# A change to a kernel

A Trainium2 kernel in Tile. Each change is traced through the code before it is run; then its result is given, and at the end why.

## The inputs

From the reference program:

~~~python
D_MODEL = 2048
BATCH = 1
SEQ = 256
DEPTH = 1
DEC_BATCH = 8
DEC_SEQ = 8
PAST_LEN = 1024
PAGE_SIZE = 128
D_CONV = D_MODEL // 2
CONV_WIDTH = 3
HEAD_DIM = 64
N_HEADS = (D_MODEL // 2) // HEAD_DIM
N_KV_HEADS = N_HEADS // 4
GROUP = N_HEADS // N_KV_HEADS
D_ATTN = N_HEADS * HEAD_DIM
D_KV = N_KV_HEADS * HEAD_DIM
WINDOW = 128
NUM_BUCKETS = 32
MAX_DISTANCE = 128
D_FF = -(-8 * D_MODEL // (3 * 256)) * 256
EPS = 1e-6
SPLIT_SIZES = (D_CONV, D_CONV, D_CONV, D_ATTN, D_KV, D_KV, D_MODEL, D_MODEL)
D_IN_PROJ = 3 * D_CONV + D_ATTN + 2 * D_KV + 2 * D_MODEL
kernel_name = 'hybrid_shortconv_swa_sink_decoder_step'
_drawn_inputs = setup_inputs
def setup_inputs(seed: int = 0) -> dict:
    key = jax.random.key(seed)
    ks = jax.random.split(key, 20)
    f32 = jnp.float32
    wc = min(WINDOW, PAST_LEN)
    def nrm(k, shape, scale):
        return jax.random.normal(k, shape, f32) * scale
    return {
        'x_prompt': nrm(ks[0], (BATCH, SEQ, D_MODEL), 1.0),
        'x_sample': nrm(ks[1], (DEC_BATCH, DEC_SEQ, D_MODEL), 1.0),
        'cache_k': nrm(ks[2], (DEPTH, DEC_BATCH, wc, N_KV_HEADS, HEAD_DIM), 1.0),
        'cache_v': nrm(ks[3], (DEPTH, DEC_BATCH, wc, N_KV_HEADS, HEAD_DIM), 1.0),
        'state_conv': nrm(ks[4], (DEPTH, DEC_BATCH, CONV_WIDTH - 1, D_CONV), 1.0),
        'rel_bias': nrm(ks[5], (NUM_BUCKETS, N_HEADS), 0.5),
        'w_in': nrm(ks[6], (DEPTH, D_MODEL, D_IN_PROJ), D_MODEL ** -0.5),
        'w_conv': nrm(ks[7], (DEPTH, CONV_WIDTH, D_CONV), CONV_WIDTH ** -0.5),
        'w_conv_out': nrm(ks[8], (DEPTH, D_CONV, D_MODEL), D_CONV ** -0.5),
        'sinks': nrm(ks[9], (DEPTH, N_HEADS), 0.5),
        'w_attn_out': nrm(ks[10], (DEPTH, D_ATTN, D_MODEL), D_ATTN ** -0.5),
        'w_o': nrm(ks[11], (DEPTH, D_MODEL, D_MODEL), D_MODEL ** -0.5),
        'g_mix': 1.0 + nrm(ks[12], (DEPTH, D_MODEL), 0.02),
        'g_ffn': 1.0 + nrm(ks[13], (DEPTH, D_MODEL), 0.02),
        'w_gate': nrm(ks[14], (DEPTH, D_MODEL, D_FF), D_MODEL ** -0.5),
        'w_up': nrm(ks[15], (DEPTH, D_MODEL, D_FF), D_MODEL ** -0.5),
        'w_down': nrm(ks[16], (DEPTH, D_FF, D_MODEL), D_FF ** -0.5),
        'g_final': 1.0 + nrm(ks[17], (D_MODEL,), 0.02),
    }
def setup_inputs(seed=0):
    import zlib
    import numpy as np
    out = dict(_drawn_inputs(seed))
    spreads = {}
    factors = {'sinks': 8.0, 'g_ffn': 4.149, 'g_final': 2.825}
    for name, (base, spread) in spreads.items():
        noise = np.random.default_rng([zlib.crc32(name.encode()), seed]).standard_normal(out[name].shape)
        drawn = base * np.exp(spread * noise) if base else spread * noise
        out[name] = __import__('jax').numpy.asarray(drawn.astype(out[name].dtype))
    for name, factor in factors.items():
        out[name] = (out[name] * factor).astype(out[name].dtype)
    return out
~~~

## The kernel

This version passes the check below. Parts that the changes do not touch are left out, as marked.

~~~python
import math
from contextlib import ExitStack
import concourse.bass as bass
import concourse.tile as tile
from concourse import mybir
from concourse._compat import with_exitstack
F32 = mybir.dt.float32
F32R = mybir.dt.float32r
AF = mybir.ActivationFunctionType
ALU = mybir.AluOpType
AX = mybir.AxisListType
PSUM = bass.MemoryType.PSUM
D = 2048
TP, NB, TS = 256, 8, 8
T = TP + NB * TS
DC = 1024
NH, NKV, HD, GRP = 16, 4, 64, 4
DKV = NKV * HD
WIN = 128
NBK = 32
FF = 5632
EPS = 1e-6
NEG = -1.0e30
P = 128
KC = D // P
CW = 256
KT = 4
O_B, O_C, O_H, O_Q = 0, DC, 2 * DC, 3 * DC
O_GC = O_Q + NH * HD
O_GA = O_GC + D
EL = 384
VX = 16 + KC * T
LAG = 3
VW = 16
E0 = D - 512
TR = T - P
NS = 5
JS = T // NS
NP = 8
JT = T // NP
JR = P // NP
JM = 2 * JT - JR
XB = [1] * 4 + [2] * 6
LEAD_X, LEAD_C, LEAD_A, LEAD_M, LEAD_F, LEAD_L = 16, 8, 8, 24, 40, 48
TOK = [(0, 128), (128, 128), (256, 64)]
@with_exitstack
def hybrid_layer(ctx: ExitStack, tc: tile.TileContext, a: dict, o: list):
# ... lines 48 to 52 left out
    cst = ctx.enter_context(tc.tile_pool(name="cst", bufs=1))
    wp = ctx.enter_context(tc.tile_pool(name="wp", bufs=3))
    wk = ctx.enter_context(tc.tile_pool(name="wk", bufs=2))
    acc = ctx.enter_context(tc.tile_pool(name="acc", bufs=4, space=PSUM))
    aux_p = ExitStack()
    aux = [aux_p.enter_context(tc.tile_pool(name="aux", bufs=4, space=PSUM))]
    dr = ctx.enter_context(tc.tile_pool(name="dr", bufs=1, space=bass.MemoryType.DRAM))
    def ps_acc(name):
        return acc.tile([P, 512], F32, tag="acc", name=name)
    def ps_aux(name):
        return aux[0].tile([P, 512], F32, tag="aux", name=name)
    uid = [0]
    def u(s):
        uid[0] += 1
        return f"{s}_{uid[0]}"
    def after(*marks):
        es = ExitStack()
        for m in marks:
            es.enter_context(tc.issue_after(m.ins))
        return es
    UL = TP + 2 + NB * (TS + 2)
    def tmp(tag, name):
        return wk.tile([P, UL], F32, tag=tag, name=u(name))
    def raw_tile():
        return wp.tile([P, KT, CW], F32, tag="wraw", name=u("wraw"), bufs=4)
    def placed(ap):
        return ap.rearrange("p (s j) -> p s j", s=NP)
    def turns(ap):
        return ap.rearrange("p s (i b) -> p i s b", b=4)
    def fives(ap):
        return ap.rearrange("p (s j) -> p s j", s=NS)
    def rows_in(flat, lead, step, at):
        def row(k):
            return fives(flat[:, lead:lead + NS * step])[:, :, at(k):at(k) + JS]
        return row
    def row_tiles(pool, names, n, lead, tags=None):
        step = n * JS + 16
        size = -(-(lead + NS * step) // JS) * JS
        tiles = [pool.tile([P, size], F32R, tag=t, name=n_) for n_, t in zip(names, tags or names)]
        return [rows_in(t, lead, step, lambda k: k * JS) for t in tiles]
    def part_tiles():
        hi = wp.tile([P, KT, CW], F32R, tag="whi", name=u("whi"), bufs=3)
        lo = wp.tile([P, KT, CW], F32R, tag="wlo", name=u("wlo"), bufs=3)
        return hi, lo
    def split_to(hi, lo, src):
        last["hi"] = nc.scalar.activation(hi, src, AF.Copy)
        last["lo"] = nc.vector.tensor_sub(lo, src, hi.bitcast(F32))
    def load_cols(w, k0, n, c0, behind=()):
        raw = raw_tile()
        mark["load"] = nc.sync.dma_start(raw[:, :n, :], w[c0 // CW, :, k0:k0 + n, :])
        hi, lo = part_tiles()
        with after(*behind):
            split_to(hi[:, :n, :], lo[:, :n, :], raw[:, :n, :])
        return hi, lo
    mark = {}
    side_work = [None]
    pending = []
    last = {}
    def tick():
        if side_work[0] is not None:
            with after(*last.values()):
                next(side_work[0], None)
    def passes(order, end):
        seq, low = [], []
        for k, c in order:
            if end and low and low[-1][1] != c:
                seq, low = seq + low, []
            seq += [(k, c, 0), (k, c, 1)]
            low.append((k, c, 2))
            if len(low) > LAG:
                seq.append(low.pop(0))
        return seq + low
    def product(load, nk, xh, xl, name, tiles=None, loaded=None):
        ps = [ps_acc(u(name)) for _ in range(2)]
        k0 = 0
        for n in tiles or [min(KT, nk - k) for k in range(0, nk, KT)]:
            hi, lo = load(k0, n)
            if loaded:
                loaded()
            order = [(k, c) for k in range(n) for c in range(2)]
            if k0 + n == nk:
                order.sort(key=lambda kc: kc[1])
            for k, c, i in passes(order, k0 + n == nk):
                kc = k0 + k
                w, x = ((hi, xh), (hi, xl), (lo, xh))[i]
                last["mm"] = nc.tensor.matmul(
                    turns(fives(ps[c][:, :T])), w[:, k, c * P:(c + 1) * P], turns(x(kc)),
                    start=(kc == 0 and i == 0), stop=(kc == nk - 1 and i == 2),
                )
            k0 += n
            while pending:
                with after(last["lo"], last["mm"]):
                    pending.pop(0)()
            tick()
        return ps
    def two_parts(src, tags=("ta", "tb")):
        n = src.shape[-1]
        hi, lo = (wk.tile([P, UL], F32R, tag=t, name=u("part"))[:, :n] for t in tags)
        nc.scalar.activation(hi, src, AF.Copy)
        nc.vector.tensor_sub(lo, src, hi.bitcast(F32))
        return hi, lo
    def over_partitions(out, parts):
        for i, x in enumerate(parts):
            nc.tensor.matmul(out, ones_r, x, start=i == 0, stop=i == 1)
    def flip(ap):
        *rest, (step, n) = ap.ap
        return bass.AP(ap.tensor, ap.offset + (n - 1) * step, [*rest, (-step, n)])
    ident = cst.tile([P, P], F32, name="ident")
    ones = cst.tile([P, 1], F32, name="ones")
    ones_r = cst.tile([P, P], F32R, name="ones_r")
    nc.vector.memset(ones, 1.0)
    nc.vector.tensor_copy(ones_r, ones.to_broadcast([P, P]))
    st_sb = cst.tile([P, 8, 2 * NB], F32, name="st_sb")
    sink_bc = cst.tile([P, NH], F32, name="sink_bc")
    nsink = cst.tile([P, NH], F32, name="nsink")
    sink_s = cst.tile([P, 1], F32, name="sink_s")
    bias_s = cst.tile([P, WIN + TS], F32, name="bias_s")
    blk = cst.tile([64, NB], F32, name="blk")
    rb = cst.tile([P, T], F32, name="rb")
    rbsq = cst.tile([P, T], F32, name="rbsq")
    rbq = cst.tile([P, T], F32, name="rbq")
    def rstd_of(ss, shape, name, pool, out=None):
        v = pool.tile(shape, F32, tag=f"rs_v{shape[1]}", name=u(name))
        nc.vector.tensor_scalar(v, ss, 1.0 / D, EPS, op0=ALU.mult, op1=ALU.add)
        return inv_root(v, shape, name, pool, out)
    def inv_root(v, shape, name, pool, out=None):
        s = pool.tile(shape, F32, tag=f"rs_s{shape[1]}", name=u(name))
        r = pool.tile(shape, F32, tag=f"rs_r{shape[1]}", name=u(name))
        last["root"] = nc.scalar.activation(s, v, AF.Sqrt)
        nc.vector.reciprocal(r, s)
        nc.vector.scalar_tensor_tensor(s, r, -0.5, r, op0=ALU.mult, op1=ALU.mult)
        nc.vector.tensor_mul(s, s, v)
        out = r if out is None else out
        last["inv"] = nc.vector.scalar_tensor_tensor(out, s, 1.5, r, op0=ALU.add, op1=ALU.mult)
        return out
    def sum_root(ss, shape, name, pool):
        v, s, r = (pool.tile(shape, F32, name=name + x) for x in "vsr")
        nc.scalar.activation(s, ss, AF.Sqrt, bias=eps, scale=1.0 / D)
        nc.scalar.activation(v, ss, AF.Identity, bias=eps, scale=1.0 / D)
        nc.vector.reciprocal(r, s)
        nc.vector.scalar_tensor_tensor(s, r, -0.5, r, op0=ALU.mult, op1=ALU.mult)
        nc.vector.tensor_mul(s, s, v)
        nc.vector.scalar_tensor_tensor(r, s, 1.5, r, op0=ALU.add, op1=ALU.mult)
        return r
    xp = ctx.enter_context(tc.tile_pool(name="xp", bufs=1))
    xh, xl = row_tiles(xp, ("xh_t", "xl_t"), KC, LEAD_X, ("xh", "xl"))
    xv = xp.tile([P, VX + 56], F32, name="xv")
    g_mix, g_ffn, wcv, g_fin = xv[:, 0:VW], xv[:, VX:VX + 16], xv[:, VX + 16:VX + 40], xv[:, VX + 40:]
    hT = xv[:, VW:VX].rearrange("p (k t) -> p k t", k=KC)
    e_scr = dr.tile([NH, EL], F32, name="e_scr")
    def in_pair(c0, name, **kw):
        return product(lambda k0, n: load_cols(w_in, k0, n, c0), KC, xh, xl, name, **kw)
    zp = ExitStack()
    zz = zp.enter_context(tc.tile_pool(name="zz", bufs=1, side="right"))
    qs = zz.tile([P, 2, NB, GRP * TS], F32, name="qs")
    kT = zz.tile([P, 2, T], F32, name="kT")
    vT = zz.tile([P, 2, T], F32, name="vT")
    vn = [zz.tile([P, DKV], F32, name=f"vn{t}") for t in range(3)]
    xacc = zz.tile([P, T], F32, name="xacc")
    rel = zz.tile([NBK, NH], F32, name="rel")
    oh = zz.tile([NBK, WIN], F32, name="oh")
    rel_r = zz.tile([NBK, 2, NH], F32R, name="rel_r")
    oh_r = zz.tile([NBK, WIN], F32R, name="oh_r")
    sp = ExitStack()
    st = sp.enter_context(tc.tile_pool(name="st", bufs=1))
    def x_load(i, eng=nc.sync):
        c0, c1 = (VW + sum(XB[:j]) * T if 0 < j < len(XB) else j and VX + 56 for j in (i, i + 1))
        return eng.dma_start(xv[:, c0:c1], a["x_v"][:, c0:c1])
    x_load(0)
    first_w = wp.tile([P, KT // 2, 2 * DKV], F32, tag="wraw", name="first_w", bufs=4)
    nc.scalar.dma_start(first_w[:, 0, 0:CW], w_kv[0, :, 0, 0:CW])
    nc.sync.dma_start(first_w[:, 0, CW:], w_kv[0, :, 0, CW:])
    behind = x_load(1, nc.scalar)
    first_root = st.tile([P, 1], F32, name="first_root")
    nc.gpsimd.memset(ident, 0.0)
    nc.gpsimd.affine_select(
        out=ident, in_=ident, compare_op=ALU.not_equal, fill=1.0, base=0, pattern=[[-1, P]],
        channel_multiplier=1,
    )
    wm = ps_aux("wm")
    one = lambda n: nc.const_aps.tensor(1.0, [P, n], mybir.dt.bfloat16)
    for n in [CW] * 15 + [P] * 7:
        nc.tensor.matmul(wm[:, :n], one(P), one(n), start=True, stop=True)
    def x_prep(kc):
        if kc == 0:
            m1 = nc.vector.tensor_scalar(xh(kc), fives(hT[:, kc, :]), g_mix[:, kc:kc + 1], None, op0=ALU.mult)
        else:
            m1 = nc.scalar.activation(xh(kc), fives(hT[:, kc, :]), AF.Copy, scale=g_mix[:, kc:kc + 1])
        m2 = nc.vector.scalar_tensor_tensor(
            xl(kc), fives(hT[:, kc, :]), g_mix[:, kc:kc + 1], xh(kc).bitcast(F32),
            op0=ALU.mult, op1=ALU.subtract,
        )
        mark[kc] = (m1, m2)
    CK = 2 * DKV
    def load_kv(k0, n):
        raw = first_w if k0 == 0 else wp.tile([P, KT // 2, CK], F32, tag="wraw", name=u("wraw"), bufs=4)
        if k0 == 0:
            with after(behind):
                nc.scalar.activation(first_root, ones, AF.Sqrt)
        else:
            nc.sync.dma_start(raw[:, :n, :], w_kv[0, :, k0:k0 + n, :])
        hi = wp.tile([P, KT // 2, CK], F32R, tag="whi", name=u("whi"), bufs=3)
        lo = wp.tile([P, KT // 2, CK], F32R, tag="wlo", name=u("wlo"), bufs=3)
        with after(*mark[k0]):
            if k0 == 0:
                for c0, c1 in ((0, P), (P, CW), (CW, CK)):
                    last["hi"] = nc.scalar.activation(hi[:, 0, c0:c1], raw[:, 0, c0:c1], AF.Copy)
                last["lo"] = nc.vector.tensor_sub(lo[:, 0, :], raw[:, 0, :], hi[:, 0, :].bitcast(F32))
            elif k0 == 4:
                for k in range(n):
                    split_to(hi[:, k, :], lo[:, k, :], raw[:, k, :])
            else:
                split_to(hi[:, :n, :], lo[:, :n, :], raw[:, :n, :])
        return hi, lo
    def kv_product(tiles, x_after):
        ps = [ps_acc(u("kv")) for _ in range(4)]
        k0 = 0
        x_prep(0)
        for i, n in enumerate(tiles):
            hi, lo = load_kv(k0, n)
            if i == 0:
                x_prep(1)
            for b in x_after.get(i, ()):
                x_load(b)
            order = [(k, c) for k in range(n) for c in range(4)]
            if k0 + n == KC:
                order.sort(key=lambda kc: kc[1])
            seq = passes(order, k0 + n == KC)
            if i == 0:
                seq.sort(key=lambda kcm: kcm[2])
            for k, c, m in seq:
                kc = k0 + k
                if k0 and (k, c, m) == (0, 3 if n > 1 else 1, 0) and k0 + n < KC:
                    for kk in range(tiles[i + 1]):
                        x_prep(k0 + n + kk)
                    tick()
                w, x = ((hi, xh), (hi, xl), (lo, xh))[m]
                last["mm"] = nc.tensor.matmul(
                    turns(fives(ps[c][:, :T])), w[:, k, c * P:(c + 1) * P], turns(x(kc)),
                    start=(kc == 0 and m == 0), stop=(kc == KC - 1 and m == 2),
                )
            k0 += n
            if i == 0:
                tick()
        return ps
    sk = a["sinks"]
    gate = st.tile([P, 1], F32, name="gate")
    def small_loads():
        behind = nc.gpsimd.tensor_copy(gate, xh(7)[:, 0, 0:1].bitcast(F32))
        with after(behind):
            nc.gpsimd.dma_start(rel, a["rel_bias"])
            nc.gpsimd.dma_start(oh, a["c_onehot"])
            nc.gpsimd.dma_start(sink_bc, sk[0].partition_broadcast(P))
            nc.gpsimd.dma_start(sink_s, bass.AP(sk.tensor, sk.offset, [[1, NH], [0, TS], [1, 1]]))
            nc.gpsimd.dma_start(st_sb, a["state_t"])
            nc.gpsimd.dma_start(blk, a["c_block"])
    def squares(*chunks):
        for k in chunks:
            t = tmp("t" + "abcd"[k % 4], "sq")[:, :T] if k else xacc
            nc.scalar.activation(t, hT[:, k, :], AF.Square)
            if k:
                nc.vector.tensor_add(xacc, xacc, t)
    def start_rest():
        yield
        squares(0)
        yield
        squares(1)
        yield
        squares(2)
        yield
        squares(3)
        for k in range(4, 12, 2):
            yield
            if k == 6:
# ... lines 327 to 339 left out
        def tile(shape, dtype, tag, name):
            return tmp({"v": "tb", "s": "tc", "r": "td"}[tag[3]], name)[:, :shape[1]]
    def first_norm():
        squares(12, 13, 14, 15)
        nc.vector.tensor_scalar(nsink, sink_bc, -1.0, None, op0=ALU.mult)
        e_sb = pr.tile([P, 2, 2 * WIN], F32, tag="w", name="e_sb", bufs=1).rearrange("p g k -> p (g k)")[:NH, :EL]
# ... lines 346 to 369 left out
    yy = yp.enter_context(tc.tile_pool(name="yy", bufs=1))
    cv_h, cv_l = row_tiles(yy, ("cv_h", "cv_l"), 8, LEAD_C)
    at_row = 2 * NS * JS + JS
    at_t = yy.tile([P, LEAD_A + 8 * at_row + 16], F32R, name="at_t")
    def at_rows(part):
        return [rows_in(at_t, LEAD_A + ch * at_row, 2 * JS + 16, lambda _: part * JS)(0) for ch in range(8)]
    at_h, at_l = (rows.__getitem__ for rows in (at_rows(0), at_rows(1)))
    g18 = yy.tile([P, 8, 2 + 2 * NB], F32, name="g18")
    pr_p = ExitStack()
    pr = pr_p.enter_context(tc.tile_pool(name="pr", bufs=1, side="right"))
    k2 = pr.tile([P, NKV, 2, TP], F32R, name="k2")
    k2h, k2l = k2[:, :, 0], k2[:, :, 1]
    sides = pr.tile([P, 2, WIN], F32, name="sides")
# ... lines 383 to 388 left out
    def q2(ch, par):
        o = LEAD_A + ch * at_row + par * TP
        return at_t[:, o:o + TP]
    def kv_natural(t):
# ... lines 393 to 400 left out
        if t > 0:
            kn = pr.tile([P, 4, WIN], F32, tag="s", name=u("kn"), bufs=3).rearrange("p g k -> p (g k)")[:, :DKV]
# ... lines 403 to 411 left out
    def cache_shift():
        for b in range(0, NB, 2):
            for dst, src in ((nk_s, a["cache_k"]), (nv_s, a["cache_v"])):
                with after(mark["load"]):
                    nc.sync.dma_start(
                        dst[0, b:b + 2, 0:WIN - TS].rearrange("b t h d -> t b (h d)"),
                        src[0, b:b + 2, TS:WIN].rearrange("b t h d -> t b (h d)"),
                    )
                yield
    def bias_load(kv, gp):
        bias = pr.tile([P, 2, 2 * WIN], F32, tag="bias", name=u("bias"), bufs=2)
        nc.gpsimd.dma_start(
            bias,
            bass.AP(
                e_scr.tensor, e_scr.offset + (kv * GRP + gp * 2) * EL, [[1, P], [EL, 2], [1, 2 * WIN]]
            ),
        )
        return bias
    def prompt_scores(kv, gp, bias):
        j, par = kv // 2, kv % 2
        s = pr.tile([P, 4, WIN], F32, tag="s", name=u("s"), bufs=3)
# ... lines 433 to 443 left out
        w = pr.tile([P, 2, 2 * WIN], F32, tag="w", name=u("w"), bufs=1)
        nc.vector.tensor_add(w, ps1.rearrange("p (g k) -> p g k", g=2), flip(bias))
        nc.vector.tensor_max(s[:, 2:4], w[:, :, 0:WIN], w[:, :, WIN:2 * WIN])
        p0 = ps0.rearrange("p (g two k) -> p g two k", g=2, two=2)
        nc.vector.tensor_add(s[:, 0:2], p0[:, :, 0], flip(bias[:, :, 0:WIN]))
        nc.vector.tensor_add(s[:, 0:2], p0[:, :, 1], s[:, 0:2])
        return s
    def prompt_softmax(kv, gp, s):
        h0 = kv * GRP + gp * 2
        mx = wk.tile([P, 2, 2], F32, tag="mx", name=u("mx"))
        den = wk.tile([P, 2, 2], F32, tag="den", name=u("den"))
        es = wk.tile([P, 2, 2], F32, tag="es", name=u("es"))
# ... lines 456 to 461 left out
        for n in range(4):
            b, g = n // 2, n % 2
            nc.scalar.activation(
                s[:, n], s[:, n], AF.Exp, bias=mx[:, b, g:g + 1], accum_out=den[:, b, g:g + 1]
            )
        nc.scalar.activation(es, es, AF.Exp)
        return den, es
    def prompt_norm(s, den, es):
        nc.vector.tensor_add(den, den, es)
        nc.vector.reciprocal(den, den)
        for n in range(4):
            nc.vector.tensor_scalar(s[:, n], s[:, n], den[:, n // 2, n % 2:n % 2 + 1], None, op0=ALU.mult)
    def prompt_pt(s):
        pt = pr.tile([P, 3, 2 * WIN], F32, tag="pT", name=u("pT"), bufs=4)
# ... lines 476 to 500 left out
    def two_to(dh, dl, src):
        nc.scalar.activation(dh, src, AF.Copy)
        nc.vector.tensor_sub(dl, src, dh.bitcast(F32))
    def prompt_attention():
        units = [(j * 2 + par, gp) for j in range(2) for gp in range(2) for par in range(2)]
        bias, sc, sm, pts = {}, {}, {}, {}
        bias[0] = bias_load(*units[0])
        for i in range(len(units) + 3):
            if i < len(units):
                if i + 1 < len(units):
                    bias[i + 1] = bias_load(*units[i + 1])
                sc[i] = prompt_scores(*units[i], bias.pop(i))
                yield
                sm[i] = prompt_softmax(*units[i], sc[i])
# ... lines 515 to 526 left out
    def sample_attention(sm):
        kf = sm.tile([P, NB, 2, W2], F32, name="kf")
        for h in range(0, NB, 2):
            nc.gpsimd.dma_start(kf[:, h:h + 2, :, 0:WIN], a["cache_kt"][:, h:h + 2])
        s = sm.tile([P, NB, W2], F32, name="s_s")
# ... lines 532 to 555 left out
        def vals(b):
            cv = sm.tile([P, DKV], F32, tag="ckv", name=u("cv"), bufs=8)
            nc.gpsimd.dma_start(cv, a["cache_v"][0, b].rearrange("t h d -> t (h d)"))
            return cv
        cvs = {b: vals(b) for b in range(NB)}
        mx = wk.tile([P, NB], F32, tag="smx", name="smx")
        den = wk.tile([P, NB], F32, tag="sden", name="sden")
        es = wk.tile([P, NB], F32, tag="ses", name="ses")
# ... lines 564 to 567 left out
        for b in range(NB):
            nc.scalar.activation(
                s[:, b, :], s[:, b, :], AF.Exp, bias=mx[:, b:b + 1], accum_out=den[:, b:b + 1]
            )
        nc.scalar.activation(es, es, AF.Exp)
        yield
        nc.vector.tensor_add(den, den, es)
        nc.vector.reciprocal(den, den)
        for b in range(NB):
            nc.vector.tensor_scalar(s[:, b, :], s[:, b, :], den[:, b:b + 1], None, op0=ALU.mult)
        pn = sm.tile([P, NB, TS], F32, name="pnew")
        nc.vector.tensor_copy(pn, s[:, :, WIN:W2])
        yield
        ptw = sm.tile([P, NB * P], F32, name="ptw")
# ... lines 582 to 588 left out
        pns = sm.tile([64, P], F32, name="pns")
        nc.vector.tensor_copy(pns, pp[:64, 0:P])
        ptn = sm.tile([64, NB, P], F32, name="ptn")
# ... lines 592 to 623 left out
    def keys_twice():
        for kv in range(NKV):
            j, r0 = kv // 2, kv % 2 * 64
            src = kT[r0:r0 + 64, j, 0:TP]
            for o0 in (r0, 64 - r0):
                nc.scalar.activation(k2h[o0:o0 + 64, kv, :], src, AF.Copy)
            for o0 in (r0, 64 - r0):
                nc.vector.tensor_sub(k2l[o0:o0 + 64, kv, :], src, k2h[r0:r0 + 64, kv, :].bitcast(F32))
            yield
    def kv_work():
        yield from first_norm()
        for t in range(3):
            kv_natural(t)
        yield
        yield from keys_twice()
    def attention():
        yield from prompt_attention()
        pr_p.close()
        with tc.tile_pool(name="sm", bufs=1, side="right") as sm:
            yield from sample_attention(sm)
# ... lines 644 to 663 left out
    for cp in range(4):
# ... lines 665 to 672 left out
        for c in range(2):
# ... lines 674 to 686 left out
            n = UL - 2
            nc.scalar.activation(cv[:, :n], ue[:, 0:n], AF.Copy, scale=wcv[:, ch:ch + 1])
            for jj in (1, 2):
                nc.vector.scalar_tensor_tensor(
# ... lines 691 to 713 left out
    mm = mp_.enter_context(tc.tile_pool(name="mm", bufs=1, side="right"))
    m_h, m_l = row_tiles(mm, ("m_h", "m_l"), KC, LEAD_M)
    def conv_state():
        nc.gpsimd.dma_start(ncv, g18)
        yield
        yield from cache_shift()
# ... lines 720 to 745 left out
    hp = ctx.enter_context(tc.tile_pool(name="hp", bufs=1))
    hacc = hp.tile([P, T], F32, name="hacc")
    rb2 = hp.tile([P, T], F32, name="rb2")
    hh, hl = row_tiles(xp, ("hh_t", "hl_t"), KC, LEAD_X, ("xh", "xl"))
    for mp in range(8):
# ... lines 751 to 755 left out
        for c in range(2):
            k = mp * 2 + c
            nc.vector.tensor_add(hT[:, k, :], ps[c][:, :T], hT[:, k, :])
            nc.scalar.activation(hh(k), fives(hT[:, k, :]), AF.Copy, scale=g_ffn[:, k:k + 1])
            nc.vector.scalar_tensor_tensor(
                hl(k), fives(hT[:, k, :]), g_ffn[:, k:k + 1], hh(k).bitcast(F32),
# ... lines 762 to 771 left out
    aux[0] = ctx.enter_context(tc.tile_pool(name="aux2", bufs=3, space=PSUM))
    row_p = ctx.enter_context(tc.tile_pool(name="row_p", bufs=1, space=PSUM))
    rowacc = row_p.tile([P, 512], F32, name="rowacc")
    fp = ctx.enter_context(tc.tile_pool(name="fp", bufs=1))
    op = ctx.enter_context(tc.tile_pool(name="op", bufs=1))
    FH = (28, 16)
    A_ALL = NP * (FH[0] * JM + 32) + LEAD_L + FH[0] * P
    def nudge():
        x, w = (bass.AP(r.tensor, r.offset, [list(r.ap[0]), [1, P]]) for r in (hh(0), hl(0)))
        nc.tensor.matmul(ps_aux(u("nudge"))[:, :P], w, x, start=True, stop=True)
    ylow = op.tile([P, E0], F32, name="ylow")
    def a_rows(half):
        nf = FH[half]
        per = nf // 2
        step = per * JM + 16
        flat = fp.tile([P, LEAD_F + A_ALL], F32R, tag="at", name=u("a_t"))[:, LEAD_F:]
        ends = [2 * NP * step + LEAD_L + i * nf * P for i in range(3)]
        def move(k):
            g = k // per * NP * step
            return placed(flat[:, g:g + NP * step])[:, :, k % per * JM:(k % per + 1) * JM]
        low, first = (lambda k, e=e: flat[:, e + k * P:e + (k + 1) * P] for e in ends[:2])
        return move, low, first, flat[:, ends[2]:] if half else None
    def parts_of(row):
        return placed(row[:, 0:P]), placed(row[:, P:])
    def h_parts(k):
        return parts_of(hT[:, k, :])
    def down(half, c0):
        nf, f0 = FH[half], half * FH[0]
        ps = [ps_acc(u("dn")) for _ in range(4)]
        low = ps_aux(u("dl")) if c0 < E0 else rowacc
        sets = [[k] for k in range(0, nf, 2)]
        sets[-2:] = [sets[-2] + sets[-1]]
        for i, k0s in enumerate(sets):
            parts = {}
            for k0 in k0s:
                raw = wp.tile([P, 2, 512], F32, tag="wraw", name=u("wraw"), bufs=4)
                nc.sync.dma_start(raw, w_d[c0 // 512, :, f0 + k0:f0 + k0 + 2, :])
                hi = wp.tile([P, 2, 512], F32R, tag="whi", name=u("whi"), bufs=3)
                lo = wp.tile([P, 2, 512], F32R, tag="wlo", name=u("wlo"), bufs=3)
                split_to(hi, lo, raw)
                for j in range(2):
                    parts[k0 + j] = (hi[:, j, :], lo[:, j, :])
            end = i == len(sets) - 1
            order = [(k, c) for k in parts for c in range(4)]
            if end or i == 0:
                order.sort(key=lambda kc: kc[1])
            for k, c, m in passes(order, end):
                cs = slice(c * P, (c + 1) * P)
                if m == 0:
                    nc.tensor.matmul(
                        turns(placed(ps[c])), parts[k][0][:, cs], turns(a_move(k)), start=k == 0, stop=False
                    )
                elif m == 1 and c == 0:
                    nc.tensor.matmul(
                        low, a_low(k), parts[k][0], start=k == 0, stop=k == nf - 1 and c0 < E0
                    )
                elif m == 2:
                    last["mm"] = nc.tensor.matmul(
                        turns(placed(ps[c])[:, :, 0:JT]), parts[k][1][:, cs], turns(a_move(k)[:, :, 0:JT]),
                        start=False, stop=k == nf - 1,
                    )
            if pending and i % 2 == 1:
                with after(last["lo"], last["mm"]):
                    pending.pop(0)()
        mark["out"] = []
        for c in range(4):
            k = c0 // P + c
            got, (first, rest) = placed(ps[c]), h_parts(k)
            nc.vector.tensor_add(first, first, got[:, :, 0:JR])
            nc.vector.tensor_add(rest, rest, got[:, :, JR:JT])
            mark["out"].append(nc.vector.tensor_add(rest, rest, got[:, :, JT:]))
        if c0 < E0:
            ys = ylow[:, c0:c0 + 512]
            if half == 0:
                nc.scalar.activation(ys, low, AF.Copy)
            else:
                nc.vector.tensor_add(ys, low, ys)
    for half in range(2):
        f0 = 0 if half == 0 else FH[0]
        nf = FH[half]
        a_move, a_low, a_first, free = a_rows(half)
        for fpair in range(nf // 2):
            c0 = (f0 + fpair * 2) * P
            if half == 0 and fpair == 1:
                nudge()
            psg = product(
                lambda k0, n: load_cols(w_g, k0, n, c0), KC,
                hh, hl, "fg",
            )
            if half == 0 and fpair == 0:
                pss = ps_aux("pss2")
                over_partitions(pss[:, :T], two_parts(hacc, ("tc", "td")))
                rstd_of(pss[:, :T], [P, T], "r2", hp, out=rb2)
            gs = []
            for c in range(2):
                t, t2 = tmp("ta", "gs")[:, :T], tmp("tb", "sg")[:, :T]
                nc.vector.tensor_mul(t, psg[c][:, :T], rb2)
                last["sig"] = nc.scalar.activation(t2, t, AF.Sigmoid)
                nc.vector.tensor_mul(t, t, t2)
                nc.vector.tensor_mul(t, t, rb2)
                gs.append(t)
            if half == 1 and fpair == 0:
                nudge()
            psu = product(
                lambda k0, n: load_cols(w_u, k0, n, c0), KC,
                hh, hl, "fu",
            )
            for c in range(2):
                nc.vector.tensor_mul(gs[c], psu[c][:, :T], gs[c])
                f = fpair * 2 + c
                (first, rest), row = parts_of(gs[c]), a_move(f)
                nc.scalar.activation(row[:, :, JR:JT], rest, AF.Copy)
                last["hi"] = nc.scalar.activation(row[:, :, 0:JR], first, AF.Copy)
                nc.vector.tensor_sub(row[:, :, JT:], rest, row[:, :, JR:JT].bitcast(F32))
                last["lo"] = nc.vector.tensor_sub(placed(a_low(f)), first, row[:, :, 0:JR].bitcast(F32))
                if half == 1:
                    nc.scalar.activation(a_first(f), gs[c][:, 0:P], AF.Copy)
        if half == 1:
            ya = xp.tile([P, 2, D], F32, tag="xh", name="ya")
            y0, gfb = ya[:, 0, :], ya[:, 1, :]
            nc.gpsimd.dma_start(gfb, a["g_final"].partition_broadcast(P))
            ssf = op.tile([P, 4], F32, name="ssf")
            yacc = op.tile([P, TR], F32, name="yacc")
            def row_squares(i, src):
                jk = op.tile([P, 512], F32, tag="jk", name=u("jk"))
                nc.scalar.activation(
                    jk[:, :src.shape[-1]], src, AF.Square, scale=D ** -0.5, accum_out=ssf[:, i:i + 1]
                )
            def rows_of(c0):
                pt = ps_aux(u("fa"))
                for c in range(4):
                    nc.tensor.transpose(pt[:, c * P:(c + 1) * P], hT[:, c0 // P + c, 0:P], ident)
                y = y0[:, c0:c0 + 512]
                nc.vector.tensor_add(y, pt, ylow[:, c0:c0 + 512])
                row_squares(c0 // 512, y)
                nc.vector.tensor_mul(y, y, gfb[:, c0:c0 + 512])
            def rest_square(k):
                sq = tmp("td", "sq")[:, :TR] if k else yacc
                nc.scalar.activation(sq, hT[:, k, P:T], AF.Square)
                return sq
            def rest_factor(k):
                rest = hT[:, k, P:T]
                last["hi"] = nc.scalar.activation(rest, rest, AF.Copy, scale=g_fin[:, k:k + 1])
            def rest_of(chunks):
                for k in chunks:
                    sq = rest_square(k)
                    if k:
                        nc.vector.tensor_add(yacc, yacc, sq)
                    rest_factor(k)
            warm = op.tile([P, 1], F32, name="warm")
            eps = op.tile([P, 1], F32, name="eps")
            nc.vector.memset(eps, EPS)
            with after(last["sig"]):
                nc.scalar.activation(warm, ones, AF.Sqrt)
        for c0 in range(0, D if half == 0 else E0, 512):
            down(half, c0)
            if half == 1:
                pending.append(lambda c0=c0: rows_of(c0))
                pending.append(lambda c0=c0: rest_of(range(c0 // P, c0 // P + 4)))
    nf = FH[1]
    es = slice(E0, D)
    held = []
    more = xp.tile([P, 5 * KT * CW], F32R, tag="xl", name="more")
    blocks = [t[:, i * KT * CW:(i + 1) * KT * CW].rearrange("p (k n) -> p k n", k=2) for t in (free, more) for i in range(5)]
    for j in range(nf // 2):
        raw = wp.tile([P, 2, 512], F32, tag="wraw", name=u("wraw"), bufs=4)
        nc.sync.dma_start(raw, w_d[E0 // 512, :, FH[0] + 2 * j:FH[0] + 2 * j + 2, :])
        if j < 5:
            hi, lo = blocks[2 * j:2 * j + 2]
        else:
            hi = wp.tile([P, 2, 512], F32R, tag="whi", name=u("whi"), bufs=3)
            lo = wp.tile([P, 2, 512], F32R, tag="wlo", name=u("wlo"), bufs=3)
        with after(*(mark["out"][j:j + 1] if j == 2 else mark["out"][3:] if j > 2 else ())):
            split_to(hi, lo, raw)
        held += [(hi[:, i, :], lo[:, i, :]) for i in range(2)]
    ps = [ps_acc(u("dn")) for _ in range(4)]
    sets = [(k, k + 1) for k in range(0, nf, 2)]
    sets[-2:] = [sets[-2] + sets[-1]]
    for i, ks in enumerate(sets):
        end = i == len(sets) - 1
        order = [(k, c) for k in ks for c in range(4)]
        if end or i == 0:
            order.sort(key=lambda kc: kc[1])
        for k, c, m in passes(order, end):
            cs = slice(c * P, (c + 1) * P)
            if m == 0:
                nc.tensor.matmul(
                    turns(placed(ps[c])[:, :, JR:]), held[k][0][:, cs], turns(a_move(k)[:, :, JR:]),
                    start=k == 0, stop=k == nf - 1,
                )
            elif m == 2:
                last["mm"] = nc.tensor.matmul(
                    turns(placed(ps[c])[:, :, 0:JT]), held[k][1][:, cs], turns(a_move(k)[:, :, 0:JT]),
                    start=False, stop=k == nf - 1, skip_group_check=True,
                )
        if pending and i % 2 == 1:
            with after(last["lo"], last["mm"]):
                pending.pop(0)()
    s3, h3, v, s, r = (op.tile([P, 1], F32, name=n) for n in ("s3", "h3", "vf", "sf", "rr"))
    nc.vector.tensor_reduce(s3, ssf[:, 0:3], axis=AX.X, op=ALU.add)
    nc.vector.tensor_scalar(s3, s3, EPS, None, op0=ALU.add)
    nc.vector.tensor_scalar(h3, s3, -0.5, None, op0=ALU.mult)
    sqs = []
    for c in range(4):
        k = E0 // P + c
        got, (first, rest) = placed(ps[c]), h_parts(k)
        with after(*(last[n] for n in ("lo", "out") if n in last)):
            nc.vector.tensor_add(rest, rest, got[:, :, JR:JT])
            last["out"] = nc.vector.tensor_add(rest, rest, got[:, :, JT:])
        sqs.append(rest_square(k))
        with after(last["out"]):
            if c:
                nc.vector.tensor_add(yacc, yacc, sqs[c - 1])
            if c < 2:
                last["out"] = nc.vector.tensor_add(first, first, got[:, :, 0:JR])
    nc.vector.tensor_add(yacc, yacc, sqs[3])
    for c in (2, 3):
        k = E0 // P + c
        first, _ = h_parts(k)
        nc.vector.tensor_add(first, first, placed(ps[c])[:, :, 0:JR])
    for c in range(4):
        rest_factor(E0 // P + c)
    for k in range(nf):
        (wh, wl), xhk, xlk = held[k], a_first(k), a_low(k)
        for m, x in enumerate((xhk, xlk)):
            last["mm"] = nc.tensor.matmul(rowacc, x, wh, start=False, stop=k == nf - 1 and m == 1)
        if k == 3:
            with after(last["mm"]):
                pn = ps_aux("pn")
                nc.tensor.matmul(pn[:, :TR], ones_r.bitcast(F32), yacc, start=True, stop=True)
                for c in range(4):
                    last["mm"] = nc.tensor.matmul(
                        rowacc[:, c * P:(c + 1) * P], hT[:, E0 // P + c, 0:P], ident, start=False, stop=False,
                        is_transpose=True,
                    )
    rf = sum_root(pn[:, :TR], [P, TR], "rn", op)
    yqs = [raw_tile().rearrange("p k n -> p (k n)")[:, :5 * TR].rearrange("p (k t) -> p k t", t=TR) for _ in range(4)]
    ahead = ()
    for k0, k1 in ((0, 3), (3, 5), (5, 8), (8, 10), (10, 13), (13, 15), (15, KC)):
        yq = yqs[k0 // 5][:, k0 % 5:k0 % 5 + k1 - k0]
        with after(*ahead):
            ahead = (nc.vector.tensor_mul(yq, hT[:, k0:k1, P:T], rf.unsqueeze(1).to_broadcast([P, k1 - k0, TR])),)
        nc.sync.dma_start(y_r[:, k0:k1, :], yq)
    row_squares(3, rowacc)
    part = ssf[:, 3:4]
    nc.scalar.activation(s, part, AF.Sqrt, bias=s3)
    nc.vector.scalar_tensor_tensor(v, part, -0.5, h3, op0=ALU.mult, op1=ALU.add)
    nc.vector.reciprocal(r, s)
    nc.vector.scalar_tensor_tensor(v, r, r, v, op0=ALU.mult, op1=ALU.mult)
    nc.vector.scalar_tensor_tensor(r, v, 1.5, r, op0=ALU.add, op1=ALU.mult)
    mul = lambda a0, a1: nc.vector.tensor_scalar(y0[:, a0:a1], y0[:, a0:a1], r, None, op0=ALU.mult)
    act = lambda a0, a1: nc.scalar.activation(y0[:, a0:a1], y0[:, a0:a1], AF.Copy, scale=r)
    send = lambda a0, a1: nc.sync.dma_start(y_0[:, a0:a1], y0[:, a0:a1])
    mul(0, 256)
    act(768, 1152)
    send(0, 256)
    mul(256, 768)
    act(1152, E0)
    send(256, 768)
    nc.scalar.dma_start(y_0[:, 768:E0], y0[:, 768:E0])
    nc.vector.scalar_tensor_tensor(y0[:, es], rowacc, r, gfb[:, es], op0=ALU.mult, op1=ALU.mult)
    send(E0, D)
_INS = ['x_v', 'cache_k', 'cache_kt', 'cache_v', 'state_t', 'rel_bias', 'w_in', 'w_kv',
        'w_conv_out', 'sinks', 'w_attn_out', 'w_o', 'w_gate', 'w_up', 'w_down', 'g_final']
_OUTS = [(P, D), (P, KC, T - P), (1, 1, WIN, NKV, HD), (1, 1, WIN, NKV, HD),
         (1, NB, WIN, NKV, HD), (1, NB, WIN, NKV, HD), (P, 8, 2 + 2 * NB)]
def _bucket(dist):
    half = NBK // 2
    if dist < half:
        return dist
    return min(half + int(math.log(dist / half) / math.log(WIN / half) * (NBK - half)), NBK - 1)
def kernel(**inputs):
    import numpy as _np
    import concourse.bacc as _bacc
    import concourse.tile as _tile
    from concourse import mybir as _mybir
    from concourse.bass_utils import run_bass_kernel_spmd as _run
    onehot = _np.zeros((NBK, WIN), _np.float32)
    for c in range(WIN):
        onehot[_bucket(c), c] = 1.0
    block = _np.zeros((64, NB), _np.float32)
    for r in range(64):
        block[r, r // TS] = 1.0
    def by_feature(rows):
        return _np.asarray(rows).T.reshape(-1, P, rows.shape[0]).transpose(1, 0, 2)
    x = _np.concatenate([_np.asarray(inputs[n]).reshape(-1, D) for n in ("x_prompt", "x_sample")])
    vec = _np.concatenate([_np.asarray(inputs[n]).reshape(-1, P) for n in ("g_mix", "g_ffn", "w_conv", "g_final")])
    inputs["x_v"] = _np.concatenate([vec.T[:, :16], by_feature(x).reshape(P, -1), vec.T[:, 16:]], axis=1)
    inputs["state_t"] = by_feature(_np.asarray(inputs["state_conv"]).reshape(2 * NB, DC))
    inputs["cache_kt"] = _np.asarray(inputs["cache_k"]).reshape(NB, WIN, 2, P).transpose(3, 0, 2, 1)
    def by_block(w, n=CW):
        return w.reshape(-1, P, w.shape[1] // n, n).transpose(2, 1, 0, 3)
    w = _np.asarray(inputs["w_in"])[0]
    heads = _np.arange(NH * HD).reshape(2, 2, 4, HD).transpose(0, 2, 1, 3).reshape(-1)
    o_q, o_k, o_gc = 3 * DC, 3 * DC + NH * HD, 3 * DC + NH * HD + 2 * DKV
    inputs["w_in"] = by_block(_np.concatenate([w[:, :o_q], w[:, o_q + heads], w[:, o_gc:]], axis=1))
    inputs["w_kv"] = by_block(w[:, o_k:o_gc], 2 * DKV)
    inputs["w_attn_out"] = by_block(_np.asarray(inputs["w_attn_out"])[0][heads])
    for n in ("w_conv_out", "w_o", "w_gate", "w_up"):
        inputs[n] = by_block(_np.asarray(inputs[n])[0])
    inputs["w_down"] = by_block(_np.asarray(inputs["w_down"])[0], 512)
    nc = _bacc.Bacc("TRN2", target_bir_lowering=False, num_devices=1)
    arrays, args, outs = {}, {}, []
    for name, v in [(n, inputs[n]) for n in _INS] + [("c_onehot", onehot), ("c_block", block)]:
        v = _np.ascontiguousarray(v)
        arrays[f"in_{name}_dram"] = v
        args[name] = nc.dram_tensor(f"in_{name}_dram", v.shape, _mybir.dt.from_np(v.dtype), kind="ExternalInput").ap()
    for i, shape in enumerate(_OUTS):
        outs.append(nc.dram_tensor(f"out_{i}_dram", shape, F32, kind="ExternalOutput").ap())
    with _tile.TileContext(nc) as tc:
        hybrid_layer(tc, args, outs)
    r = _run(nc, [arrays], core_ids=[0])
    res = [r.results[0][f"out_{i}_dram"] for i in range(len(_OUTS))]
    ncv = _np.asarray(res.pop()).transpose(2, 1, 0)
    rest = _np.asarray(res[1]).transpose(2, 1, 0).reshape(T - P, D)
    res[:2] = _np.concatenate([res[0], rest[:TP - P]])[None], rest[TP - P:].reshape(NB, TS, D)
    res.insert(4, ncv[:2].reshape(1, 1, 2, DC))
    return (*res, ncv[2:].reshape(1, NB, 2, DC))
~~~

## The check

Each version is built for the chip and then run in the instruction-level simulator with its race detector on. The run must end, and the outputs must be finite and agree with the reference within bounds. A version can fail by a data race, a semaphore race, a deadlock, NaN or inf, wrong values, a read of memory that it has not written, or a refusal by the build. The simulator fills memory that was never written with NaN and refuses most reads of bytes that still belong to an earlier tile. Tile gives a tile its slot at its first write; tiles of one tag take their slots in the order in which the code first writes them, while other ready work may be reordered; a deadlock over slots is found when the kernel is built. The race detector takes semaphore waits and drains, with what follows from them, as order. Queue order serves between TensorE's matmuls and transposes, except in the row-tile case below; on another engine it does not order a compute instruction's write after an earlier compute instruction's read, whatever the distance. It also counts as data races, when nothing orders them, two engines on one PSUM bank and 32-partition quadrant, reads included; two matmuls from different row tiles of one tiling mode into one bank and quadrant; and two Pool instructions in which different Q7 cores both read or both write the same 16 partitions, the cores being counted from each operand's start partition. A wait on an engine's compute instruction covers its earlier compute instructions. Most reads of SBUF or PSUM bytes last written under another tensor's name are refused, padding included.

## Change 1, to the kernel above

~~~diff
--- before.py
+++ after.py
@@ -187,9 +187,8 @@
         return out
     def sum_root(ss, shape, name, pool):
         v, s, r = (pool.tile(shape, F32, name=name + x) for x in "vsr")
-        nc.scalar.activation(s, ss, AF.Sqrt, bias=eps, scale=1.0 / D)
+        nc.scalar.activation(r, ss, AF.Abs_reciprocal_sqrt, bias=eps, scale=1.0 / D)
         nc.scalar.activation(v, ss, AF.Identity, bias=eps, scale=1.0 / D)
-        nc.vector.reciprocal(r, s)
         nc.vector.scalar_tensor_tensor(s, r, -0.5, r, op0=ALU.mult, op1=ALU.mult)
         nc.vector.tensor_mul(s, s, v)
         nc.vector.scalar_tensor_tensor(r, s, 1.5, r, op0=ALU.add, op1=ALU.mult)
@@ -922,7 +921,7 @@
             eps = op.tile([P, 1], F32, name="eps")
             nc.vector.memset(eps, EPS)
             with after(last["sig"]):
-                nc.scalar.activation(warm, ones, AF.Sqrt)
+                nc.scalar.activation(warm, ones, AF.Abs_reciprocal_sqrt)
         for c0 in range(0, D if half == 0 else E0, 512):
             down(half, c0)
             if half == 1:
@@ -967,7 +966,7 @@
         if pending and i % 2 == 1:
             with after(last["lo"], last["mm"]):
                 pending.pop(0)()
-    s3, h3, v, s, r = (op.tile([P, 1], F32, name=n) for n in ("s3", "h3", "vf", "sf", "rr"))
+    s3, h3, v, r = (op.tile([P, 1], F32, name=n) for n in ("s3", "h3", "vf", "rr"))
     nc.vector.tensor_reduce(s3, ssf[:, 0:3], axis=AX.X, op=ALU.add)
     nc.vector.tensor_scalar(s3, s3, EPS, None, op0=ALU.add)
     nc.vector.tensor_scalar(h3, s3, -0.5, None, op0=ALU.mult)
@@ -1014,9 +1013,8 @@
         nc.sync.dma_start(y_r[:, k0:k1, :], yq)
     row_squares(3, rowacc)
     part = ssf[:, 3:4]
-    nc.scalar.activation(s, part, AF.Sqrt, bias=s3)
+    nc.scalar.activation(r, part, AF.Abs_reciprocal_sqrt, bias=s3)
     nc.vector.scalar_tensor_tensor(v, part, -0.5, h3, op0=ALU.mult, op1=ALU.add)
-    nc.vector.reciprocal(r, s)
     nc.vector.scalar_tensor_tensor(v, r, r, v, op0=ALU.mult, op1=ALU.mult)
     nc.vector.scalar_tensor_tensor(r, v, 1.5, r, op0=ALU.add, op1=ALU.mult)
     mul = lambda a0, a1: nc.vector.tensor_scalar(y0[:, a0:a1], y0[:, a0:a1], r, None, op0=ALU.mult)
~~~

### Trace

1. The hunks, in order.
- `sum_root`: the `AF.Sqrt` into `s` becomes `AF.Abs_reciprocal_sqrt` into `r`, with the same `bias=eps, scale=1.0 / D`; `nc.vector.reciprocal(r, s)` goes. Tiles rnv, rns, rnr in pool `op`, [128, 192].
- `warm`: the function of the warming activation changes from Sqrt.
- The tuple of [P, 1] tiles loses "sf" and the name `s`.
- The final factor: activation of `part` with `bias=s3` writes `r` instead of `s`; the reciprocal goes.

2. `sum_root` values. With x = ss/D + EPS, the old code formed s = sqrt(x), r = 1/s. The new code forms r ≈ 1/sqrt(|x|) in one instruction. ss is a ones-matmul of `yacc`, a sum of squares, so ss ≥ 0, x ≥ 1e-6 and the absolute value changes nothing. Then `s = (r * -0.5) * r` gives -0.5r², `tensor_mul(s, s, v)` gives -0.5r²x, and `(s + 1.5) * r` is the Newton step r(1.5 - 0.5xr²). The algebra holds for any good seed r.

3. Is `s` read before it is written, now that the activation into it is gone? Its first access is `scalar_tensor_tensor(s, r, -0.5, r, ...)`, where `s` is the output; the inputs are only `r`. The next line reads `s` after that write. `r` is wholly written by the activation, [128, 192] from `pn[:, :TR]` of the same shape. `v` still comes from the Identity line. No unwritten read.

4. Order between engines. The removed reciprocal was the DVE consumer of ScalarE's `s`. Now DVE's first `scalar_tensor_tensor` reads ScalarE's `r` directly; Tile tracks that RAW and issues the wait. The second activation (v) follows on the same engine, and `tensor_mul(s, s, v)` reads it, also tracked. The last line overwrites `r`, which DVE itself read two instructions before; Tile tracks that WAR as well, and the same in-place write stood before. `rf` readers wait on this last write. The two PSUM reads of `pn` are both ScalarE's, as before, after the matmul that wrote it.

5. Slots and space. `sum_root` still makes three tiles with distinct names in `op` at bufs=1; only the order of first writes changes (r, v, s), and distinct tags take distinct slots. The other hunk drops one small tile. Space cannot grow.

6. Final factor. `r` = rsqrt(part + s3), where s3 = ssf[0:3] sum + EPS and `row_squares(3, rowacc)` writes column 3 before `part` is read. `v = part * -0.5 + h3` = -0.5x since h3 = -0.5·s3. `v = (r * r) * v` = -0.5xr², with `r` as the [P, 1] scalar pointer and as input 0. `r = (v + 1.5) * r`. This is the same Newton form. `r` is written whole by ScalarE first; `mul`, `act` and the last `scalar_tensor_tensor` take the refined one.

7. Does anything still use the dropped outer `s`? After the tuple, printed lines use s3, h3, v, r, part and `es`; `mul`, `act`, `send` name none of it. `sum_root` binds its own `s`. No dangling name.

8. Is the new function legal? Operands match the old: fp32 PSUM or SBUF input, [P, 1] bias, fp32 SBUF output. `ActivationFunctionType` must hold `Abs_reciprocal_sqrt`; the Trainium skill's ScalarE page warns of accuracy issues for `Rsqrt` and `Reciprocal` and gives a list of members ending in an ellipsis. It does not say whether this member exists or how accurate it is. This remains open, a risk of build refusal.

9. Accuracy if accepted. With relative seed error e, the Newton step leaves about 1.5e². Even e = 1e-3 ends at 1.5e-6. The old seed went through the same correction, so a looser table is absorbed.

10. Table sets. The warm call on `ones` = 1.0 gives 1, finite. Sqrt remains at `first_root` and `inv_root`; sigmoid and exp also exist. The Trainium skill's activation table page states that at most 8 sets fit a NEFF and that the back end places the loads, so one more set fits and a switch is only time. Square, Copy and Identity between them are cheap functions found in the sets. `eps` is memset before `sum_root` reads it, unchanged.

11. Weighing: data flow, order, shapes and names all close. The riskiest new access is DVE's read of ScalarE's `r` with no reciprocal between, closed by the activation's full write and the tracked dependency. The remaining doubt is acceptance of the enum member (step 8). The forecast is a pass.

Verdict before the run: it passes the check (chance of passing: 83 in 100).

### Result

The version passed the check.

## Why change 1 passed

A near version read memory that it had not written, or went out of bounds:

~~~text
RuntimeError: Attempt to read data for sbuf tensor rns_15783 (id: 1743) accessed memory that's potentially conflicting with
  - m_l_3298 (line 91, id: 399)
~~~

From that version to this one:

~~~diff
--- before.py
+++ after.py
@@ -188,7 +188,6 @@
     def sum_root(ss, shape, name, pool):
         v, s, r = (pool.tile(shape, F32, name=name + x) for x in "vsr")
-        nc.scalar.activation(r, ss, AF.Ln, bias=eps, scale=1.0 / D)
+        nc.scalar.activation(r, ss, AF.Abs_reciprocal_sqrt, bias=eps, scale=1.0 / D)
         nc.scalar.activation(v, ss, AF.Identity, bias=eps, scale=1.0 / D)
-        nc.vector.reciprocal(r, s)
         nc.vector.scalar_tensor_tensor(s, r, -0.5, r, op0=ALU.mult, op1=ALU.mult)
         nc.vector.tensor_mul(s, s, v)
@@ -923,5 +922,5 @@
             nc.vector.memset(eps, EPS)
             with after(last["sig"]):
-                nc.scalar.activation(warm, ones, AF.Sqrt)
+                nc.scalar.activation(warm, ones, AF.Abs_reciprocal_sqrt)
         for c0 in range(0, D if half == 0 else E0, 512):
             down(half, c0)
@@ -968,5 +967,5 @@
             with after(last["lo"], last["mm"]):
                 pending.pop(0)()
-    s3, h3, v, s, r = (op.tile([P, 1], F32, name=n) for n in ("s3", "h3", "vf", "sf", "rr"))
+    s3, h3, v, r = (op.tile([P, 1], F32, name=n) for n in ("s3", "h3", "vf", "rr"))
     nc.vector.tensor_reduce(s3, ssf[:, 0:3], axis=AX.X, op=ALU.add)
     nc.vector.tensor_scalar(s3, s3, EPS, None, op0=ALU.add)
@@ -1015,7 +1014,6 @@
     row_squares(3, rowacc)
     part = ssf[:, 3:4]
-    nc.scalar.activation(s, part, AF.Sqrt, bias=s3)
+    nc.scalar.activation(r, part, AF.Abs_reciprocal_sqrt, bias=s3)
     nc.vector.scalar_tensor_tensor(v, part, -0.5, h3, op0=ALU.mult, op1=ALU.add)
-    nc.vector.reciprocal(r, s)
     nc.vector.scalar_tensor_tensor(v, r, r, v, op0=ALU.mult, op1=ALU.mult)
     nc.vector.scalar_tensor_tensor(r, v, 1.5, r, op0=ALU.add, op1=ALU.mult)
~~~

The place most likely to break was `sum_root`, where the activation that filled `s` disappears. It holds because the reader of `s` disappears with it: `nc.vector.reciprocal(r, s)` is gone, and `nc.scalar.activation(r, ss, AF.Abs_reciprocal_sqrt, bias=eps, scale=1.0 / D)` writes all of `r` first. The first access to `s` is then the output of `scalar_tensor_tensor(s, r, -0.5, r, ...)`, which reads only `r`.

The near version shows the fault this avoids. It also sent its first activation (`AF.Ln`) into `r`, yet kept `nc.vector.reciprocal(r, s)`. That line reads `rns`, which nothing in `sum_root` had written. The message names exactly that tensor, `rns_15783`, and the earlier owner of its bytes, `m_l_3298`. The deciding rule, from the check and the message, is that for most reads a tile's bytes must be written under its own name before they are read.

The values hold because the new seed approximates 1/sqrt(x), as the removed pair did, and the kept step `(s + 1.5) * r` corrects it. The final factor follows the same pattern: `r` is written by the activation before `scalar_tensor_tensor(v, r, r, v, ...)`, and `s` has left both the tuple and the code.

The trace in hindsight. The forecast was right. Step 3 decided it: `s` is first accessed as an output and `r` is fully written before that. Step 6 does the same for the final factor and step 7 for the dropped name.



The pass settles step 8's open doubt for the build and the simulator: the member is accepted and the outputs that rest on it are within bounds. Its accuracy on the chip is not run. Step 9's figure recounts: 1.5 × (1e-3)² = 1.5e-6.

To carry over. When one activation replaces a root and a reciprocal, check that the reader of the old intermediate tile goes with its writer, and that the tile's next access is a write.
